# A change to a kernel

A Trainium2 kernel in Tile. Each change is traced through the code before it is run; then its result is given, and at the end why.

## The inputs

From the reference program:

~~~python
D_MODEL = 1024
BATCH = 1
SEQ = 1024
DEPTH = 1
HD = 64
QBLK = 128
A_GROUPS = 3
A_HEADS = 8
A_PATTERNS = ((128, 1), (512, 4), (2048, 16))
A_QKV_W = A_GROUPS * A_HEADS * HD
BRANCH_W = A_HEADS * HD
B_HEADS = 8
B_KV = 2
NSA_CMP_BLK = 32
NSA_CMP_STRIDE = 16
NSA_CMP_HIDDEN = 256
NSA_SEL_BLK = 64
NSA_N_SEL = 16
NSA_WINDOW = 512
C_HEADS = 8
C_KV = 2
C_WINDOW = 128
N_BRANCH = 3
DEEPNORM_ALPHA = (2 * DEPTH) ** 0.25
DEEPNORM_BETA = (8 * DEPTH) ** -0.25
LN_EPS = 1e-5
NEG = -1e30
FORCE_SCORE = 1e4
ATTN_SCALE = HD ** -0.5
IN_WIDTHS = (A_QKV_W, A_QKV_W, A_QKV_W, BRANCH_W,
             B_HEADS * HD, B_KV * HD, B_KV * HD, B_KV * HD, B_KV * HD, B_KV * HD, B_KV * HD,
             BRANCH_W, B_HEADS * 3,
             C_HEADS * HD, C_KV * HD, C_KV * HD, BRANCH_W,
             N_BRANCH * D_MODEL)
IN_COLS = sum(IN_WIDTHS)
kernel_name = "hybrid_dilated_nsa_swa_gated_deepnorm"
_drawn_inputs = setup_inputs
def setup_inputs(seed: int = 0) -> dict:
    key = jax.random.key(seed)
    ks = jax.random.split(key, 11)
    x = jax.random.normal(ks[0], (BATCH, SEQ, D_MODEL), jnp.float32)
    w_in = jax.random.normal(ks[1], (DEPTH, D_MODEL, IN_COLS), jnp.float32) * D_MODEL ** -0.5
    b_in = 0.02 * jax.random.normal(ks[2], (DEPTH, IN_COLS), jnp.float32)
    w_cmp1 = jax.random.normal(ks[3], (DEPTH, 2, NSA_CMP_BLK * HD, NSA_CMP_HIDDEN), jnp.float32) * (NSA_CMP_BLK * HD) ** -0.5
    w_cmp2 = jax.random.normal(ks[4], (DEPTH, 2, NSA_CMP_HIDDEN, HD), jnp.float32) * NSA_CMP_HIDDEN ** -0.5
    cmp_pos = 0.02 * jax.random.normal(ks[5], (DEPTH, 2, NSA_CMP_BLK, HD), jnp.float32)
    sinks = 0.5 * jax.random.normal(ks[6], (DEPTH, C_HEADS), jnp.float32)
    w_branch = jax.random.normal(ks[7], (DEPTH, N_BRANCH, BRANCH_W, D_MODEL), jnp.float32) * (BRANCH_W ** -0.5 * DEEPNORM_BETA)
    w_out = jax.random.normal(ks[8], (DEPTH, D_MODEL, D_MODEL), jnp.float32) * (D_MODEL ** -0.5 * DEEPNORM_BETA)
    ln_g = 1.0 + 0.02 * jax.random.normal(ks[9], (DEPTH, D_MODEL), jnp.float32)
    ln_b = 0.02 * jax.random.normal(ks[10], (DEPTH, D_MODEL), jnp.float32)
    return {"x": x, "w_in": w_in, "b_in": b_in, "w_cmp1": w_cmp1, "w_cmp2": w_cmp2,
            "cmp_pos": cmp_pos, "sinks": sinks, "w_branch": w_branch, "w_out": w_out,
            "ln_g": ln_g, "ln_b": ln_b}
def setup_inputs(seed=0):
    import zlib
    import numpy as np
    out = dict(_drawn_inputs(seed))
    spreads = {}
    factors = {'b_in': 8.0, 'cmp_pos': 64.0, 'sinks': 23.617, 'ln_g': 8.107, 'ln_b': 8.315}
    for name, (base, spread) in spreads.items():
        noise = np.random.default_rng([zlib.crc32(name.encode()), seed]).standard_normal(out[name].shape)
        drawn = base * np.exp(spread * noise) if base else spread * noise
        out[name] = __import__('jax').numpy.asarray(drawn.astype(out[name].dtype))
    for name, factor in factors.items():
        out[name] = (out[name] * factor).astype(out[name].dtype)
    return out
~~~

## The kernel

This version passes the check below. Parts that the changes do not touch are left out, as marked.

~~~python
from contextlib import ExitStack
import numpy as np
import concourse.bass as bass
import concourse.tile as tile
from concourse import mybir
from concourse._compat import with_exitstack
F32 = mybir.dt.float32
F32R = mybir.dt.float32r
AF = mybir.ActivationFunctionType
OP = mybir.AluOpType
PSUM = bass.MemoryType.PSUM
P = 128
S = 1024
D = 1024
KT = 8
NB = 8
BIG = 1.0e30
INIT = 3.0e38
ALPHA = 2.0 ** 0.25
EPS = 1e-5
SEL_W, CMP_W = 1024, 120
TILES = {}
# ... lines 23 to 41 left out
NT = _n
def _columns():
# ... lines 44 to 46 left out
    at = dict(zip(names, np.concatenate([[0], np.cumsum(w)[:-1]])))
    cols = np.zeros((NT, P), np.int64)
    i = np.arange(P)
    for key, n in TILES.items():
# ... lines 51 to 56 left out
        elif key[0] == "mg":
            cols[n] = at["mg"] + 1024 * key[1] + 128 * key[2] + i
        else:
            cols[n] = at[key[0]] + np.where(i < 64, 64 * key[1] + i, 64 * (key[1] + 4) + i - 64)
    return cols, at["bgate"] + np.arange(24)
def _constants():
    f = np.float32
    p = np.arange(P)[:, None]
    u = np.arange(SEL_W)[None, :]
    d = p + 896 - u
    sel = np.where(d >= 0, d, BIG).astype(f)
    v = np.arange(P)[None, :]
    far = np.where(v > p, p + 512 - v, BIG).astype(f)
    u = np.arange(CMP_W)[None, :]
    d = p - 16 * (u - 56) - 31
    cmp_ = np.where(d >= 0, d, BIG).astype(f)
    i, r = p % 32, p // 32
    v = np.arange(256)[None, :]
    d = i + 224 - v
    g1 = np.where((d >= 0) & (d <= 128), 4 * d, BIG).astype(f)
    g2 = np.where((d >= 0) & (d <= 512) & (d % 4 == 0), 4 * d, BIG).astype(f)
    d = 4 * i + r + 128 - v
    g0 = np.where((d >= 0) & (d <= 128), d, BIG).astype(f)
    d = p + 128 - v
    c = np.where((d >= 0) & (d <= 127), d, BIG).astype(f)
    ident = np.eye(P, dtype=f)
    rows = (p >= 31).astype(f)
    summ = ((np.arange(P)[:, None] % 32) == np.arange(24)[None, :]).astype(f)
    return np.concatenate([ident, rows, summ, sel, far, cmp_, g1, g2, g0, c], axis=1)
C_ID, C_ROW, C_SUM, C_SEL = 0, 128, 129, 153
C_A = C_SEL + SEL_W + P + CMP_W
C_C = C_A + 768
C_ALL = C_C + 256
B_STRIP = SEL_W + P + CMP_W
NG, NH, NE, NPS = 23, 30, 6, 4
LAG_MID, LAG_BACK = 3.0, 1.5
NWOP = 18
AHEAD = 2
NPR = 3
C_FIRST, B_FIRST = (0, 0), (5, 3)
A_FILL = {(0, 0): 1, (0, 2): 2, (0, 3): 3, (0, 4): 3, (0, 5): 1, (0, 6): 1, (0, 7): 1, (3, 5): 1}
TAP = None
def tap(name, ap):
    if TAP is not None:
        TAP(name, ap)
@with_exitstack
def trunk(ctx: ExitStack, tc: tile.TileContext, xt, x, w, wg, bt, bg, w1, w2, pos, sinks, wbr, wout,
          lng, lnb, const, out):
    nc = tc.nc
    a_slope = [float(2.0 ** (-8.0 * (i + 1) / 24)) for i in range(24)]
    b_slope = [float(2.0 ** -(i + 1)) for i in range(8)]
    cpool = ctx.enter_context(tc.tile_pool(name="cpool", bufs=1))
    dpsum = tc.tile_pool(name="psum", bufs=8, space=PSUM)
    psum = dpsum.__enter__()
    dram = ctx.enter_context(tc.tile_pool(name="dram", bufs=1, space=bass.MemoryType.DRAM))
    ident = cpool.tile([P, P], F32, name="ident")
    btile = cpool.tile([P, NT], F32, name="btile")
    sink = cpool.tile([P, 8], F32, name="sink")
    nsink = cpool.tile([P, 8], F32, name="nsink")
    gts = cpool.tile([P, 8, 24], F32, name="gts")
    rowm = cpool.tile([P, 1], F32, name="rowm")
    ydram = {}
    hdram = {}
    def load(dst, src):
        nc.sync.dma_start(out=dst, in_=src)
    def store(dst, src):
        nc.sync.dma_start(out=dst, in_=src)
    free = {"act": 0.0, "dve": 0.0, "pool": 0.0, "now": 0.0}
    def busy(e, us):
        free[e] = max(free[e], free["now"]) + us
    def pick(**us):
        e = min(us, key=lambda k: max(free[k], free["now"]) + us[k])
        busy(e, us[e])
        return e
    def width(ap):
        return int(np.prod(ap.shape[1:])) / 1000.0
    def evac_copy(o, i):
        n = width(i)
        if pick(act=0.05 + 0.84 * n, dve=0.07 + 1.04 * n) == "act":
            nc.scalar.copy(o, i)
        else:
            nc.vector.tensor_copy(o, i)
    def high(o, i):
        n = width(i)
        if pick(act=0.1 + 0.84 * n, dve=0.07 + 0.53 * n) == "act":
            nc.scalar.copy(o, i)
        else:
            nc.vector.tensor_copy(o, i)
    def combine(op, o, a, b):
        n = width(a)
        e = nc.gpsimd if pick(dve=0.07 + 1.04 * n, pool=0.1 + 2.2 * n) == "pool" else nc.vector
        e.tensor_tensor(o, a, b, op=op)
    def split(o_hi, o_lo, i):
        high(o_hi, i)
        combine(OP.subtract, o_lo, i, o_hi.bitcast(F32))
    def mm3(ps, hi, lo, mh, ml, first, last):
        n = len(mh)
        for k in range(n):
            h, l = hi[:, k * P:(k + 1) * P], lo[:, k * P:(k + 1) * P]
            nc.tensor.matmul(ps, h, mh[k], start=(first and k == 0), stop=False, skip_group_check=True)
            nc.tensor.matmul(ps, h, ml[k], start=False, stop=False, skip_group_check=True)
            nc.tensor.matmul(ps, l, mh[k], start=False, stop=(last and k == n - 1), skip_group_check=True)
    XOPS = ("b21", "t4", "b22", "t3", "t1", "t2", "b11")
    dpool = tc.tile_pool(name="dpool", bufs=2)
    dp = dpool.__enter__()
    xh, xl = {}, {}
    for o in XOPS:
        xh[o] = [dp.tile([P, 512], F32R, name=f"xh_{o}{j}", bufs=1) for j in range(4)]
        xl[o] = [dp.tile([P, 512], F32R, name=f"xl_{o}{j}", bufs=1) for j in range(4)]
    wgt = dp.tile([P, KT, 32], F32, tag="raw", name="wgt", bufs=2)
    load(wgt, wg)
    gsum = [psum.tile([P, 512], F32, tag="ps", name=f"gs{h}") for h in range(2)]
    for j in range(4):
        r1 = dp.tile([P, S], F32, tag="out", name=f"xr1{j}", bufs=5)
        r2 = dp.tile([P, S], F32, tag="out", name=f"xr2{j}", bufs=5)
        load(r1, xt[j])
        load(r2, xt[4 + j])
        for k, r in ((j, r1), (4 + j, r2)):
            for h in range(2):
                g = k % 4
                nc.tensor.matmul(gsum[h][32 * g:32 * g + 32], wgt[:, k], r[:, h * 512:(h + 1) * 512],
                                 start=(k < 4), stop=(k >= 4), skip_group_check=True, tile_position=(0, 32 * g))
        v = {"b11": r1[:, :512], "b21": r2[:, :512], "b22": r2[:, 512:]}
        b12 = r1[:, 512:]
        for o in ("t1", "t2", "t3", "t4"):
            v[o] = dp.tile([P, 512], F32, tag="st", name=f"x{o}{j}", bufs=4)
        def xsplit(o, j=j, v=v):
            nc.scalar.copy(xh[o][j], v[o])
            nc.vector.tensor_sub(xl[o][j], v[o], xh[o][j].bitcast(F32))
        xsplit("b11")
        nc.gpsimd.tensor_sub(v["t1"], b12, v["b11"])
        nc.gpsimd.tensor_sub(v["t2"], v["b22"], v["t1"])
        xsplit("t2")
        xsplit("t1")
        xsplit("b21")
        nc.gpsimd.tensor_sub(v["t3"], v["b22"], b12)
        nc.gpsimd.tensor_sub(v["t4"], v["b21"], v["t2"])
        xsplit("t3")
        xsplit("b22")
        xsplit("t4")
    load(btile, bt)
    def small_setup():
        load(ident, const[:, C_ID:C_ID + P])
        load(rowm, const[:, C_ROW:C_ROW + 1])
        load(sink, sinks.to_broadcast([P, 8]))
        nc.vector.tensor_scalar(nsink, sink, -1.0, None, op0=OP.mult)
    def gates_b():
        selm = dp.tile([P, 24], F32, tag="sel", name="selm", bufs=1)
        load(selm, const[:, C_SUM:C_SUM + 24])
        bgb = dp.tile([P, 24], F32, tag="sel2", name="bgb", bufs=1)
        load(bgb, bg.to_broadcast([P, 24]))
        gx = dp.tile([P, S], F32, tag="out", name="gx", bufs=5)
        for h in range(2):
            nc.scalar.copy(gx[:, h * 512:(h + 1) * 512], gsum[h])
        gp = psum.tile([P, 8, 24], F32, tag="ps", name="gp")
        for b in range(8):
            nc.tensor.matmul(gp[:, b], gx[:, b * P:(b + 1) * P], selm, start=(b == 0), stop=(b == 7),
                             skip_group_check=True)
        nc.vector.tensor_tensor(gts, gp, bgb[:, None, :].to_broadcast([P, 8, 24]), op=OP.add)
        nc.scalar.activation(gts, gts, AF.Tanh, scale=0.5)
        nc.vector.tensor_scalar(gts, gts, 0.5, 0.5, op0=OP.mult, op1=OP.add)
        nc.vector.tensor_scalar(gts[:, 0, 0:24:3], gts[:, 0, 0:24:3], rowm, None, op0=OP.mult)
    def stack(key, o):
        hi = [dp.tile([P, S], F32R, tag="out", name="hi", bufs=5) for s in range(2)]
        half_ = [(slice(0, 64), slice(64, 128)), (slice(64, 128), slice(0, 64))]
        if key[0] == "aq":
            def view(t):
                return t.rearrange("p (b i r) -> p b r i", b=8, r=4)
# ... lines 225 to 229 left out
        if key[0] in ("bq", "cq"):
            for s, (t, (a, b)) in enumerate(zip(hi, half_)):
                c = -0.125 / b_slope[key[1] + 4 * s]
                nc.scalar.mul(t[a], o[a], c)
                nc.vector.scalar_tensor_tensor(t[b], o[a], c, t[a].bitcast(F32), op0=OP.mult, op1=OP.subtract)
            return hi
        lo = [o.bitcast(F32R), dp.tile([P, S], F32R, tag="out", name="lo", bufs=5)]
# ... lines 237 to 244 left out
    def dense_pair(k1, k2, queue):
        n1, n2 = TILES[k1], TILES[k2]
        raw = dp.tile([P, 2, 1024], F32, tag="raw", name=f"w{n1}", bufs=2)
# ... lines 248 to 256 left out
        for o in ("s1", "s2", "s3", "s4"):
            v[o] = dp.tile([P, 512], F32, tag="st", name=f"{o}_{n1}", bufs=4)
        hi, lo = {}, {}
        def split(o):
            hi[o] = dp.tile([P, 512], F32R, tag="wop", name=f"h{o}_{n1}", bufs=NWOP)
            lo[o] = dp.tile([P, 512], F32R, tag="wop", name=f"l{o}_{n1}", bufs=NWOP)
            nc.scalar.copy(hi[o], v[o])
            nc.gpsimd.tensor_sub(lo[o], v[o], hi[o].bitcast(F32))
# ... lines 265 to 271 left out
        ps = [psum.tile([P, 512], F32, tag="ps", name=f"dn{n1}_{i}") for i in range(5)]
        tm = {o: dp.tile([P, 512], F32, tag="tm", name=f"{o}{n1}", bufs=6) for o in ("c1", "c2", "c5", "c3")}
        def prod(i, a, b, first, last):
            mm3(ps[i], hi[a], lo[a], xh[b], xl[b], first, last)
        o1 = dp.tile([P, S], F32, tag="out", name=f"o{n1}", bufs=5)
        o2 = dp.tile([P, S], F32, tag="out", name=f"o{n2}", bufs=5)
        def half(o, h, key, src):
            r = fold(key)
            if r > 1:
                return (o.rearrange("p (r c) -> p c r", r=r)[:, h * 512 // r:(h + 1) * 512 // r],
                        src.rearrange("p (c r) -> p c r", r=r))
            return o[:, h * 512:(h + 1) * 512], src
        prod(0, "a11", "b11", True, True)
        nc.scalar.copy(tm["c1"], ps[0])
        prod(1, "s2", "t2", True, True)
        nc.vector.tensor_add(tm["c2"], ps[1], tm["c1"])
        prod(2, "s1", "t1", True, True)
        nc.scalar.activation(tm["c5"], ps[2], AF.Identity, bias=b2, scale=1.0)
        prod(0, "a12", "b21", False, True)
        d, e = half(o1, 0, k1, ps[0])
        nc.scalar.activation(d, e, AF.Identity, bias=b1, scale=1.0)
        prod(3, "s3", "t3", True, True)
        nc.vector.tensor_add(tm["c3"], ps[3], tm["c2"])
        d, e = half(o2, 1, k2, tm["c3"])
        nc.gpsimd.tensor_add(d, e, half(o2, 1, k2, tm["c5"])[1])
        prod(2, "s4", "b22", False, True)
        d, e = half(o1, 1, k1, ps[2])
        nc.vector.scalar_tensor_tensor(d, e, b1, half(o1, 1, k1, tm["c2"])[1], op0=OP.add, op1=OP.add)
        prod(4, "a22", "t4", True, True)
        d, e = half(o2, 0, k2, ps[4])
        nc.vector.scalar_tensor_tensor(d, e, b2, half(o2, 0, k2, tm["c3"])[1], op0=OP.add, op1=OP.add)
        for k, o in ((k1, o1), (k2, o2)):
            if k[0] in ("bq", "cq") or k in ("bsk", "bwk", "ck") or k[0] in ("aq", "ak") and k[2] == 0:
                parts = stack(k, o)
                hdram[k] = [dram.tile([P, S], F32, name=f"h{TILES[k]}_{i}") for i in range(len(parts))]
# ... lines 307 to 309 left out
            if k[0] == "av" or k in ("bsv", "bwv", "cv"):
                v_ = dp.tile([P, 8, P], F32, tag="out", name="vt", bufs=5)
                to_tokens(o, v_)
                o = v_.rearrange("p a b -> p (a b)")
            elif k[0] == "mg":
                nc.scalar.activation(o, o, AF.Tanh, scale=0.5)
            elif k[0] in ("ag", "bg", "cg"):
                t_ = dp.tile([P, S], F32, tag="out", name="gt", bufs=5)
                nc.scalar.activation(t_, o, AF.Tanh, scale=0.5)
                nc.vector.scalar_tensor_tensor(t_, t_, 1.0, o, op0=OP.add, op1=OP.mult)
                o = t_
            hdram[k] = dram.tile([P, S], F32, name=f"h{TILES[k]}")
            queue.dma_start(out=hdram[k], in_=o)
    def fold(key):
        if key in ("bck", "bcv"):
            return 2
        return 4 if key[0] in ("aq", "ak", "av") and key[2] > 0 else 1
    def to_tokens(vt, v):
        for h in range(2):
            tp = psum.tile([P, 4, P], F32, tag="ps", name="tv")
            for j in range(4):
                nc.tensor.transpose(tp[:, j], vt[:, (4 * h + j) * P:(4 * h + j + 1) * P], ident)
            evac_copy(v[:, 4 * h:4 * h + 4], tp)
    kc = [cpool.tile([P, 64], F32R, name=f"kc{i}") for i in range(4)]
    vc = cpool.tile([63, 2, 64], F32, name="vc")
    btq = cpool.tile([P, NT], F32, name="btq")
    nc.vector.tensor_scalar(btq, btile, -0.125, None, op0=OP.mult)
    pairs = [(("mg", 0, 0), ("mg", 0, 1)), (("cq", 0), ("cq", 1)), (("cq", 2), ("cq", 3)), ("ck", "cv")]
    for p in (0, 2):
        for g in range(3):
            pairs += [((t, p, g), (t, p + 1, g)) for t in ("aq", "ak", "av")]
    pairs += [("bck", "bcv"), ("bsk", "bwk"), ("bsv", "bwv"), (("bq", 0), ("bq", 1)), (("bq", 2), ("bq", 3))]
    for br in "abc":
        pairs += [((br + "g", p), (br + "g", p + 1)) for p in (0, 2)]
    for b in range(3):
        pairs += [(("mg", b, d), ("mg", b, d + 1)) for d in range(0, 8, 2) if b or d]
    for i, (k1, k2) in enumerate(reversed(pairs)):
        dense_pair(k1, k2, nc.gpsimd if i == len(pairs) - 1 else nc.sync)
        if i == 0:
            small_setup()
# ... lines 350 to 354 left out
    def pool(name, **kw):
        pools[name] = tc.tile_pool(name=name, reuse_waits="tile", **kw)
        return pools[name].__enter__()
    def close(name):
        pools.pop(name).__exit__(None, None, None)
    psum = pool("apsum", bufs=2, space=PSUM)
    ap = pool("ab", bufs=2)
    def slot(name, dt=F32, shape=(P, 1024)):
        return ap.tile(list(shape), dt, tag="g", name=name, bufs=NG)
    def hslot(name, dt=F32, shape=(P, 512)):
        return ap.tile(list(shape), dt, tag="h", name=name, bufs=NH)
    def etile(n, name, i):
        return ap.tile([P, n], F32, tag=f"e{i}", name=name, bufs=NE)
    def small(n, tag):
        return ap.tile([P, n], F32, tag=tag, name=tag, bufs=8)
    def ps_s(shape, name):
        return psum.tile(shape, F32, tag="s", name=name, bufs=NPS)
    def ps_t(shape, name):
        return psum.tile(shape, F32, tag="tr", name=name, bufs=NPR)
    def ps_v(name):
        return psum.tile([P, 4, P], F32, tag="pv", name=name, bufs=8 - NPS - NPR)
    waiting = {"mid": [], "back": []}
    def drain(stage, left):
        q = waiting[stage]
        while q and sum(u[0] for u in q[1:]) >= left:
            u = q.pop(0)
            u[1 if stage == "mid" else 2]()
            if stage == "mid":
                waiting["back"].append(u)
                drain("back", LAG_BACK)
    def unit(us, front, mid, back):
        free["now"] += us
        front()
        waiting["mid"].append([us, mid, back])
        drain("mid", LAG_MID)
    def flush(n=0):
        while waiting["mid"] or waiting["back"]:
            q = waiting["mid" if waiting["mid"] else "back"]
            u = q.pop(0)
            if q is waiting["mid"]:
                u[1]()
                waiting["back"].append(u)
            else:
                u[2]()
            filled(n)
    def softmin(e, ps, strip, init, m, scale=1.0):
        busy("dve", 0.08 + 1.04 * width(e))
        nc.vector.tensor_tensor_reduce(e, ps, strip, scale, init, OP.add, OP.min, m)
    def expo(e, m, den):
        busy("act", 0.28 + 0.84 * width(e))
        nc.scalar.activation(e, e, AF.Exp, bias=m, scale=-1.0, accum_out=den)
    def scale_by(e, c):
        n = width(e)
        to = pick(dve=0.13 + 0.53 * n, pool=0.15 + 2.2 * n, act=0.19 + 0.84 * n)
        if to == "pool":
            nc.gpsimd.tensor_mul(e, e, c.to_broadcast(list(e.shape)))
        elif to == "dve":
            nc.vector.tensor_scalar(e, e, c, None, op0=OP.mult)
        else:
            nc.scalar.activation(e, e, AF.Copy, scale=c)
    def gated(key, pv, gate, cols, view=lambda t: t):
        n = cols.stop - cols.start
        h, c = divmod(cols.start, 512)
        y = hslot("y", shape=(P, n))
        busy("dve", 0.07 + 1.04 * n / 1000)
        nc.vector.tensor_mul(view(y), pv, view(gate))
        if (key, h) not in ydram:
            ydram[key, h] = dram.tile([P, 512], F32, name="y_%s%d_%d" % (*key, h))
        nc.gpsimd.dma_start(out=ydram[key, h][:, c:c + n], in_=y)
    def fetch(key, t):
        load(t if len(t.shape) == 2 else t.rearrange("p a b -> p (a b)"), hdram[key])
        return t
    def branch_steps(br, out_tile, halves=(0, 1), ahead=AHEAD):
        bi = "abc".index(br)
        yh, yl, wt = {}, {}, {}
        def prepare(h, d):
            if d == 0:
                for p in range(4):
                    yr = hslot(f"yr{br}{p}")
                    load(yr, ydram[(br, p), h])
                    yh[h, p] = hslot(f"yh{br}{p}", F32R)
                    yl[h, p] = hslot(f"yl{br}{p}", F32R)
                    split(yh[h, p], yl[h, p], yr)
            raw = hslot(f"wr{br}{d}")
            hi = hslot(f"wh{br}{d}", F32R)
            lo = hslot(f"wl{br}{d}", F32R)
            load(raw, wbr[bi, d])
            split(hi, lo, raw)
            th = hslot(f"th{br}{d}")
            load(th, hdram["mg", bi, d][:, h * 512:(h + 1) * 512])
            wt[h, d] = hi, lo, th
        def step(h, d):
            hi, lo, th = wt[h, d]
            ps = psum.tile([P, 512], F32, tag="s", name="dbr", bufs=NPS)
            mm3(ps, hi, lo, [yh[h, p] for p in range(4)], [yl[h, p] for p in range(4)], True, True)
            m = hslot(f"m{br}{d}")
            busy("dve", 0.6)
            nc.vector.scalar_tensor_tensor(m, th, 1.0, ps, op0=OP.add, op1=OP.mult)
            out_tile(h, d, m)
        todo = [(h, d) for h in halves for d in range(8)]
        steps = [(0, lambda: [prepare(*hd) for hd in todo[:ahead]])]
        for i, hd in enumerate(todo):
            steps.append((2.6, lambda i=i, hd=hd: ([prepare(*x) for x in todo[i + ahead:i + ahead + 1]], step(*hd))))
        return steps
    mdram = {}
    def merge_first(h, d, m):
        mdram[h, d] = dram.tile([P, 512], F32, name=f"m1_{h}{d}")
        store(mdram[h, d], m)
    def merge_add(h, d, m):
        t = hslot(f"ma{d}")
        load(t, mdram[h, d])
        combine(OP.add, m, m, t)
    def merge_next(h, d, m):
        merge_add(h, d, m)
        mdram[h, d] = dram.tile([P, 512], F32, name=f"m2_{h}{d}")
        store(mdram[h, d], m)
    fill = []
    def filled(n=1):
        for _ in range(n):
            if fill:
                us, step = fill.pop(0)
                step()
                free["now"] += us
                for q in waiting.values():
                    if q:
                        q[-1][0] += us
    def compress_steps(which):
        w1s, d = {}, {}
        def tmp(name):
            return hslot(f"{name}{which}")
        def loads():
            h = hdram["bck" if which == 0 else "bcv"]
            d["k2"] = [tmp(f"k2{s}") for s in range(2)]
            for s in range(2):
                for o in range(2):
                    load(d["k2"][s][64 * o:64 * o + 64], h[64 * s:64 * s + 64, 512 * o:512 * o + 512])
            d["pt"] = ap.tile([P, 16], F32, tag="pos", name=f"pos{which}", bufs=2)
            load(d["pt"], pos[which])
            for c in range(4):
                chunk(c)
        def chunk(c):
            w1s[c] = hslot(f"w1_{which}{c}", shape=(P, 2, 256))
            load(w1s[c], w1[which, c])
        def first(c):
            if c == 0:
                d["ph"] = ps_s([P, 256], f"ph{which}")
            if c + 4 < 8:
                chunk(c + 4)
            st = hslot("cst", shape=(P, 2, 128))
            for s in range(2):
                src = d["k2"][s][:, 2 * c:2 * c + 8 * 62 + 2]
                for j in range(2):
                    nc.vector.tensor_scalar(st[:, j, 63 * s:63 * s + 63], src[:, j:j + 8 * 62 + 1:8],
                                            d["pt"][:, 2 * c + j:2 * c + j + 1], None, op0=OP.add)
            for j in range(2):
                nc.tensor.matmul(d["ph"][:126], st[:, j, :126], w1s[c][:, j], start=(c == 0 and j == 0),
                                 stop=(c == 7 and j == 1))
        def gelu():
            x1, x2, th = [tmp(n)[:126, :256] for n in ("cx", "cx2", "cth")]
            nc.scalar.copy(x1, d["ph"][:126])
            nc.vector.tensor_mul(x2, x1, x1)
            nc.vector.tensor_scalar(x2, x2, 0.044715, 1.0, op0=OP.mult, op1=OP.add)
            nc.vector.tensor_mul(x2, x2, x1)
            nc.scalar.activation(th, x2, AF.Tanh, scale=float(np.sqrt(2.0 / np.pi)))
            nc.vector.scalar_tensor_tensor(x1, th, 1.0, x1, op0=OP.add, op1=OP.mult)
            d["x1"] = x1
            d["wt"] = tmp("cw2")[:, :128].rearrange("p (a b) -> p a b", a=2)
            load(d["wt"], w2[which])
        def turn():
            tp = ps_t([P, 2, 126], "xtp")
            for c in range(2):
                nc.tensor.transpose(tp[:, c], d["x1"][:, c * P:(c + 1) * P], ident[:126, :126])
            d["hT"] = tmp("chT")[:, :252].rearrange("p (a b) -> p a b", a=2)
            nc.vector.tensor_copy(d["hT"], tp)
        def second_k():
            hT, wt = d["hT"], d["wt"]
            po = ps_t([P, 64], "pkc")
            for s in range(2):
                for c in range(2):
                    nc.tensor.matmul(po[64 * s:64 * s + 64, :63], wt[:, c], hT[:, c, 63 * s:63 * s + 63],
                                     start=(c == 0), stop=(c == 1), skip_group_check=True)
            t = tmp("kct")[:, :64]
            nc.vector.memset(t, 0.0)
            nc.vector.tensor_scalar(t[:, :63], po[:, :63], 0.5, None, op0=OP.mult)
            for s in range(2):
                a, b = slice(64 * s, 64 * s + 64), slice(64 - 64 * s, 128 - 64 * s)
                for c in (a, b):
                    nc.vector.tensor_copy(kc[s][c], t[a])
                    nc.vector.tensor_sub(kc[2 + s][c], t[a], kc[s][a].bitcast(F32))
        def second_v():
            hT, wt = d["hT"], d["wt"]
            po = ps_t([63, 2, 64], "pvc")
            for s in range(2):
                for c in range(2):
                    nc.tensor.matmul(po[:, s], hT[:, c, 63 * s:63 * s + 63], wt[:, c],
                                     start=(c == 0 and s == 0), stop=(c == 1), skip_group_check=True)
            nc.vector.tensor_scalar(vc, po, 0.5, None, op0=OP.mult)
        return [(0, loads)] + [(1.0, lambda c=c: first(c)) for c in range(8)] + [
            (0, gelu), (0.3, turn), (0.3, second_v if which else second_k)]
    def a_load(p):
        t = {g: [fetch((x, p, g), slot(f"{x}{p}{g}")) for x in ("aq", "ak")] for g in (1, 2)}
        t[0] = [a_near(p, 0)]
        for g in range(3):
            t[g].append(fetch(("av", p, g), slot(f"av{p}{g}", shape=(P, 8, P))))
        return t
    def a_near(p, h):
        ts = [hslot(f"a0_{p}{h}{i}") for i in range(6)]
        for t, src in zip(ts, hdram["aq", p, 0] + hdram["ak", p, 0]):
            load(t, src[:, h * 512:(h + 1) * 512])
        return [t.bitcast(F32R) for t in ts]
    def a_attention(p, t):
        strips = []
        for s in range(2):
            st = slot(f"ast{p}{s}", shape=(P, 768))
            h = 2 * p + s
            for i, g in enumerate((1, 2, 0)):
                nc.vector.tensor_scalar(st[:, 256 * i:256 * i + 256],
                                        con_a[:, 256 * i:256 * i + 256],
                                        a_slope[8 * g + h], None, op0=OP.mult)
            strips.append(st)
        u_, st = fetch(("ag", p), slot(f"ag{p}")), {}
        for b in range(NB):
            if b == 2:
                t[0].insert(1, a_near(p, 1))
            unit(1.6 + 0.1 * b, *a_unit(p, b, t, strips, u_, st))
            filled(A_FILL.get((p, b), 0))
    def a_unit(p, b, t, strips, gate, st):
        v0, (q1, k1, v1), (q2, k2, v2) = t[0][-1], t[1], t[2]
        v1, v2 = [v.rearrange("p (r c) d -> p r c d", r=4) for v in (v1, v2)]
        gb, bl = divmod(b, 4)
        nch = gb + 1
        wid = 32 * (b + 1)
        n0 = 256 if b else 128
        npad = nch * P
        n1 = 2 * nch
# ... lines 590 to 668 left out
    def stacked(key, s, h):
        t = hslot(f"{key[0]}{key[1]}{s}{h}")
        load(t, hdram[key][s][:, h * 512:(h + 1) * 512])
        return t.bitcast(F32R)
    def keys(key, first=None):
        n = 64 if first else 0
        ts = [slot(f"{key}{i}", shape=(P, 1024 + n)) for i in range(4)]
        for i, t in enumerate(ts):
            load(t[:, n:n + 1024], hdram[key][i])
            if first:
                nc.vector.tensor_copy(t[:, :n].bitcast(F32R), first[i])
        return [t.bitcast(F32R) for t in ts]
    def values(key):
        return fetch(key, slot(key, shape=(P, 8, P)))
    def scores(pss, qs, ks, b, c0, n):
        bl = slice(b % 4 * P, b % 4 * P + P)
        for s in range(2):
            for i in range(2):
                nc.tensor.matmul(pss[s], qs[s][:, bl], ks[2 * i + s][:, c0:c0 + n], start=(i == 0), stop=(i == 1))
    def halves(br, us, unit_of, first):
        for h in range(2):
            if (br, h) == ("b", 1):
                fill.extend(first_b)
            for pp in range(2):
                ps = (2 * pp, 2 * pp + 1)
                qs, gates = {}, {}
                for p in ps:
                    qs[p] = [stacked((br + "q", p), 0, h)]
                    gates[p] = hslot(f"{br}g{p}{h}")
                    qs[p].append(stacked((br + "q", p), 1, h))
                for p in ps:
                    load(gates[p], hdram[br + "g", p][:, h * 512:(h + 1) * 512])
                state = {}
                for b in range(4 * h, 4 * h + 4):
                    for p in ps:
                        n, i = 16, 8 * pp + 2 * (b % 4) + p % 2
                        if br == "c":
                            n, i = 32, 16 * h + i
                        if i >= first[h]:
                            filled(-(-len(fill) // (n - i)))
                        unit(us(b), *unit_of(p, b, qs[p], gates, state))
    def turned(state, b, s, c, w):
        g = c // w
        if (b, s, g) not in state:
            state[b, s, g] = (slot if w == 4 else hslot)("pt", shape=(P, w, 2, P))
        return state[b, s, g]
    def products(state, b, p, vs, w, br, gates):
        if p % 2 == 0:
            return
        if b % 2 == 0:
            state["pv"] = ps_v("pv").rearrange("p (q b) n -> p q b n", q=2)
        pv = state["pv"]
        for j, (v, n) in enumerate(vs):
            for s in range(2):
                nc.tensor.matmul(pv[64 * s:64 * s + 64, :, b % 2], v[s], state[b, s, j // w][:n, j % w],
                                 start=(j == 0), stop=(j == len(vs) - 1), skip_group_check=True)
        if b % 2 == 1:
            c = b % 4 // 2 * 256
            for i in range(2):
                q = p - 1 + i
                gated((br, q), pv[:, i].rearrange("p b n -> p (b n)"), gates[q][:, c:c + 256],
                      slice((b - 1) * P, (b + 1) * P))
    def b_unit(p, b, qs, gates, state):
        nsel = (b + 1) * P
        near = min(b + 1, 4) * P
        far = P if b >= 4 else 0
        tot = near + far + 64
        so, co = 896 - 128 * b, P + 56 - 8 * b
# ... lines 737 to 739 left out
        def front():
            mn = [small(3, "mn") for s in range(2)]
            for s in range(2):
                u["e1"].append(etile(nsel, "be1", 0))
                u["e2"].append(etile(tot, "be2", 1))
            sl = [b_slope[p + 4 * s] for s in range(2)]
            for c, c1 in zip(cut, cut[1:]):
                ps = [ps_s([P, 512], "bs1") for s in range(2)]
                scores([x[:, :c1 - c] for x in ps], qs, kse, b, c, c1 - c)
                for s in range(2):
# ... lines 750 to 754 left out
                    softmin(u["e1"][s][:, i - 64:c1 - 64], ps[s][:, i - c:c1 - c], con_b[:, so + i - 64:so + c1 - 64],
                            mn[s][:, 1:2] if c else INIT, mn[s][:, 1:2], sl[s])
            ps = [ps_s([P, 512], "bs2") for s in range(2)]
            scores([x[:, :near] for x in ps], qs, kwi, b, (b + 1) * P - near, near)
# ... lines 759 to 777 left out
        def mid():
            nfar = (near + far) // P
            for s in range(2):
                e1, e2 = u["e1"][s], u["e2"][s]
                units = [(e1, j, P) for j in range(b + 1)] + [(e2, j, P) for j in range(nfar)] + [(e2, nfar, 64)]
                for u0 in range(0, len(units), 4):
                    us = units[u0:u0 + 4]
                    tp = ps_t([P, 4, P], "btp")
                    for j, (e, k, n) in enumerate(us):
                        nc.tensor.transpose(tp[:n, j], e[:, k * P:k * P + n], ident)
                    pt = turned(state, b, s, u0, 4)[:, :, p % 2]
                    nf = sum(n == P for _, _, n in us)
                    if nf:
                        evac_copy(pt[:, :nf], tp[:, :nf])
                    if nf < len(us):
                        evac_copy(pt[:64, nf], tp[:64, nf])
        def back():
            vs = [vse[:, j] for j in range(b + 1)]
            vs += [vwi[:, b + 1 - near // P + j] for j in range(near // P)]
            vs += [vwi[:, b - 4]] if far else []
            vs = [([v[:, :64], v[:, 64:]], P) for v in vs] + [([vc[:, 0], vc[:, 1]], 63)]
            products(state, b, p, vs, 4, "b", gates)
        return front, mid, back
    def c_unit(p, b, qs, gates, state):
        n = 256 if b else 128
        nk = n // P
        u = {}
        def front():
            mn, den, rc = small(2, "mn"), small(2, "den"), small(2, "rc")
            ps = [ps_s([P, 256], "cs") for s in range(2)]
            u["e"] = [etile(257, "ce", s) for s in range(2)]
            scores([x[:, :n] for x in ps], qs, kc_, b, (b + 1) * P - n, n)
            for s in range(2):
                h = p + 4 * s
                nc.gpsimd.tensor_copy(u["e"][s][:, n:n + 1], nsink[:, h:h + 1])
                softmin(u["e"][s][:, :n], ps[s][:, :n], con_c[:, 256 - n:256], nsink[:, h:h + 1], mn[:, s:s + 1],
                        b_slope[h])
                expo(u["e"][s][:, :n + 1], mn[:, s:s + 1], den[:, s:s + 1])
            nc.vector.reciprocal(rc, den)
            for s in range(2):
                scale_by(u["e"][s][:, :n], rc[:, s:s + 1])
        def mid():
            tp = ps_t([P, 2, 2, P], "ctp")
            for s in range(2):
                for j in range(nk):
                    nc.tensor.transpose(tp[:, s, j], u["e"][s][:, j * P:(j + 1) * P], ident)
            for s in range(2):
                evac_copy(turned(state, b, s, 0, 2)[:, :nk, p % 2], tp[:, s, :nk])
        def back():
            vs = [vcc[:, b + 1 - nk + j] for j in range(nk)]
            products(state, b, p, [([v[:, :64], v[:, 64:]], P) for v in vs], 2, "c", gates)
        return front, mid, back
    wo, ms = [], {}
    def out_weights():
        for k in range(KT):
            w, hi, lo = slot(f"wo{k}"), slot(f"woh{k}", F32R), slot(f"wol{k}", F32R)
            load(w, wout[k])
            split(hi, lo, w)
            wo.append((hi, lo))
    def merged(h, d, m):
        ms[h, d] = hslot(f"mh{h}{d}", F32R), hslot(f"ml{h}{d}", F32R)
        split(*ms[h, d], m)
    def merge_last(h, d, m):
        merge_add(h, d, m)
        merged(h, d, m)
    def block_out(b):
        h, cm = b // 4, slice(b % 4 * P, b % 4 * P + P)
        c = slice(b * P, (b + 1) * P)
        xr, sq = etile(1024, f"xres{b}", 0), etile(1024, f"sq{b}", 0)
        load(xr, x[c, :])
        nc.scalar.mul(xr, xr, ALPHA)
        mu, v_ = small(5, "mu"), small(4, "vv")
        for i in range(2):
            ch = slice(i * 512, (i + 1) * 512)
            ps = ps_s([P, 512], "do")
            for k in range(KT):
                (mh, ml), (hi, lo) = ms[h, k], wo[k]
                nc.tensor.matmul(ps, mh[:, cm], hi[:, ch], start=(k == 0), stop=False)
                nc.tensor.matmul(ps, mh[:, cm], lo[:, ch], start=False, stop=False)
                nc.tensor.matmul(ps, ml[:, cm], hi[:, ch], start=False, stop=(k == KT - 1))
            nc.vector.scalar_tensor_tensor(xr[:, ch], ps, 0.25, xr[:, ch], op0=OP.mult, op1=OP.add,
                                           accum_out=mu[:, i:i + 1])
        nc.vector.tensor_add(mu[:, 2:3], mu[:, 0:1], mu[:, 1:2])
        nc.vector.tensor_scalar(mu[:, 3:4], mu[:, 2:3], -1.0 / D, None, op0=OP.mult)
        nc.scalar.activation(sq, xr, AF.Square, bias=mu[:, 3:4], scale=1.0, accum_out=mu[:, 4:5])
        nc.vector.tensor_scalar(v_[:, 0:1], mu[:, 4:5], 1.0 / D, EPS, op0=OP.mult, op1=OP.add)
        nc.scalar.activation(v_[:, 1:2], v_[:, 0:1], AF.Sqrt)
        nc.vector.reciprocal(v_[:, 2:3], v_[:, 1:2])
        nc.vector.scalar_tensor_tensor(v_[:, 3:4], v_[:, 0:1], v_[:, 2:3], v_[:, 1:2], op0=OP.mult, op1=OP.add)
        nc.vector.reciprocal(v_[:, 0:1], v_[:, 3:4])
        nc.vector.tensor_scalar(v_[:, 1:2], v_[:, 0:1], 2.0, None, op0=OP.mult)
        nc.vector.tensor_scalar(xr, xr, mu[:, 3:4], v_[:, 1:2], op0=OP.add, op1=OP.mult)
        nc.vector.tensor_mul(sq, xr, gb)
        nc.gpsimd.tensor_add(sq, sq, bb)
        nc.sync.dma_start(out=out[c, :], in_=sq)
    con_a = slot("con_a", shape=(P, 768))
    load(con_a, const[:, C_A:C_A + 768])
    t = a_load(0)
    fill += compress_steps(0) + compress_steps(1)
    a_attention(0, t)
    con_c = ap.tile([P, 256], F32, name="con_c", bufs=1)
    load(con_c, const[:, C_C:C_C + 256])
    con_f = ap.tile([P, P + CMP_W], F32, name="con_f", bufs=1)
    load(con_f, const[:, C_SEL + SEL_W:C_SEL + B_STRIP])
    for p in range(1, 4):
        a_attention(p, a_load(p))
    kc_, vcc = keys("ck"), values("cv")
    fill += branch_steps("a", merge_first)
    halves("c", lambda b: 0.9, c_unit, C_FIRST)
    con_b = slot("con_b")
    load(con_b, const[:, C_SEL:C_SEL + SEL_W])
    kse, kwi = keys("bsk", kc), keys("bwk")
    vse, vwi = values("bsv"), values("bwv")
    fill += branch_steps("c", merge_next)
    first_b, last_b = branch_steps("b", merge_next, (0,)), branch_steps("b", merge_last, (1,), 2)
    halves("b", lambda b: 0.7 + 0.35 * 2 * (min(b + 1, 5) + b + 1), b_unit, B_FIRST)
    flush()
    filled(99)
    out_weights()
    gb, bb = slot("lng"), slot("lnb")
    load(gb, lng.to_broadcast([P, D]))
    load(bb, lnb.to_broadcast([P, D]))
    for d in range(8):
        m = hslot(f"m{d}")
        load(m, mdram[0, d])
        merged(0, d, m)
    for b in range(4):
        block_out(b)
    fill += last_b
    filled(99)
    for b in range(4, 8):
        block_out(b)
    close("ab")
    close("apsum")
def build(arrays):
    import concourse.bacc as bacc
    nc = bacc.Bacc("TRN2", target_bir_lowering=False, num_devices=1)
    args = [nc.dram_tensor(f"in_{n}", a.shape, mybir.dt.from_np(a.dtype), kind="ExternalInput").ap()
            for n, a in arrays.items()]
    out = nc.dram_tensor("out_0", (S, D), F32, kind="ExternalOutput").ap()
    with tile.TileContext(nc, schedule_with_timeline_sim=True) as tc:
        trunk(tc, *args, out)
    return nc
def layout(inputs):
    g = {k: np.asarray(v) for k, v in inputs.items()}
    x = np.ascontiguousarray(g["x"][0])
    cols, gate = _columns()
    w_in, b_in = g["w_in"][0], g["b_in"][0]
    perm = np.concatenate([np.where(np.arange(P) < 64, 64 * p + np.arange(P), 64 * (p + 3) + np.arange(P))
                           for p in range(4)])
    wbr = np.stack([g["w_branch"][0, 0], g["w_branch"][0, 1][perm], g["w_branch"][0, 2][perm]])
    a = {
        "xt": np.ascontiguousarray(x.T).reshape(KT, P, S),
        "x": x,
        "w": np.ascontiguousarray(w_in[:, cols].reshape(KT, P, NT, P).transpose(2, 1, 0, 3)).reshape(NT, P, KT * P),
        "wg": np.pad(w_in[:, gate].reshape(KT, P, 24).transpose(1, 0, 2), ((0, 0), (0, 0), (0, 8))),
        "bt": np.ascontiguousarray(b_in[cols].T),
        "bg": b_in[gate].reshape(1, 24),
        "w1": np.ascontiguousarray(g["w_cmp1"][0].reshape(2, 8, 2, P, 256).transpose(0, 1, 3, 2, 4)),
        "w2": np.ascontiguousarray(g["w_cmp2"][0].reshape(2, 2, P, 64).transpose(0, 2, 1, 3)),
        "pos": np.ascontiguousarray(g["cmp_pos"][0].reshape(2, 16, P).transpose(0, 2, 1)),
        "sinks": g["sinks"].reshape(1, 8),
        "wbr": np.ascontiguousarray(wbr.reshape(3, 4, P, 8, P).transpose(0, 3, 2, 1, 4)).reshape(3, 8, P, 512),
        "wout": np.ascontiguousarray(g["w_out"][0].reshape(KT, P, D)),
        "lng": g["ln_g"].reshape(1, D),
        "lnb": g["ln_b"].reshape(1, D),
        "const": _constants(),
    }
    return {k: np.ascontiguousarray(v) for k, v in a.items()}
def kernel(**inputs):
    from concourse.bass_utils import run_bass_kernel_spmd
    arrays = layout(inputs)
    nc = build(arrays)
    r = run_bass_kernel_spmd(nc, [{f"in_{n}": a for n, a in arrays.items()}], core_ids=[0])
    return np.asarray(r.results[0]["out_0"]).reshape(1, S, D)
~~~

## The check

Each version is built for the chip and then run in the instruction-level simulator with its race detector on. The run must end, and the outputs must be finite and agree with the reference within bounds. A version can fail by a data race, a semaphore race, a deadlock, NaN or inf, wrong values, a read of memory that it has not written, or a refusal by the build. The simulator fills memory that was never written with NaN and refuses most reads of bytes that still belong to an earlier tile. Tile gives a tile its slot at its first write; tiles of one tag take their slots in the order in which the code first writes them, while other ready work may be reordered; a deadlock over slots is found when the kernel is built.

## Change 1, to the kernel above

~~~diff
--- before.py
+++ after.py
@@ -95,6 +95,7 @@
 NPR = 3
 C_FIRST, B_FIRST = (0, 0), (5, 3)
 A_FILL = {(0, 0): 1, (0, 2): 2, (0, 3): 3, (0, 4): 3, (0, 5): 1, (0, 6): 1, (0, 7): 1, (3, 5): 1}
+T_FILL = ((0, 1), (1, 1), (1, 2), (2, 2))
 TAP = None
 def tap(name, ap):
     if TAP is not None:
@@ -840,15 +841,16 @@
     def merge_last(h, d, m):
         merge_add(h, d, m)
         merged(h, d, m)
-    def block_out(b):
+    late = []
+    def block_out(b, n=(0, 0)):
         h, cm = b // 4, slice(b % 4 * P, b % 4 * P + P)
         c = slice(b * P, (b + 1) * P)
+        halves_ = [slice(i * 512, (i + 1) * 512) for i in range(2)]
         xr, sq = etile(1024, f"xres{b}", 0), etile(1024, f"sq{b}", 0)
         load(xr, x[c, :])
         nc.scalar.mul(xr, xr, ALPHA)
         mu, v_ = small(5, "mu"), small(4, "vv")
-        for i in range(2):
-            ch = slice(i * 512, (i + 1) * 512)
+        for i, ch in enumerate(halves_):
             ps = ps_s([P, 512], "do")
             for k in range(KT):
                 (mh, ml), (hi, lo) = ms[h, k], wo[k]
@@ -857,19 +859,23 @@
                 nc.tensor.matmul(ps, ml[:, cm], hi[:, ch], start=False, stop=(k == KT - 1))
             nc.vector.scalar_tensor_tensor(xr[:, ch], ps, 0.25, xr[:, ch], op0=OP.mult, op1=OP.add,
                                            accum_out=mu[:, i:i + 1])
+            filled(n[i])
         nc.vector.tensor_add(mu[:, 2:3], mu[:, 0:1], mu[:, 1:2])
         nc.vector.tensor_scalar(mu[:, 3:4], mu[:, 2:3], -1.0 / D, None, op0=OP.mult)
         nc.scalar.activation(sq, xr, AF.Square, bias=mu[:, 3:4], scale=1.0, accum_out=mu[:, 4:5])
+        nc.vector.scalar_tensor_tensor(xr, xr, mu[:, 3:4], gb, op0=OP.add, op1=OP.mult)
         nc.vector.tensor_scalar(v_[:, 0:1], mu[:, 4:5], 1.0 / D, EPS, op0=OP.mult, op1=OP.add)
         nc.scalar.activation(v_[:, 1:2], v_[:, 0:1], AF.Sqrt)
         nc.vector.reciprocal(v_[:, 2:3], v_[:, 1:2])
         nc.vector.scalar_tensor_tensor(v_[:, 3:4], v_[:, 0:1], v_[:, 2:3], v_[:, 1:2], op0=OP.mult, op1=OP.add)
         nc.vector.reciprocal(v_[:, 0:1], v_[:, 3:4])
         nc.vector.tensor_scalar(v_[:, 1:2], v_[:, 0:1], 2.0, None, op0=OP.mult)
-        nc.vector.tensor_scalar(xr, xr, mu[:, 3:4], v_[:, 1:2], op0=OP.add, op1=OP.mult)
-        nc.vector.tensor_mul(sq, xr, gb)
-        nc.gpsimd.tensor_add(sq, sq, bb)
-        nc.sync.dma_start(out=out[c, :], in_=sq)
+        for ch in halves_ if b == NB - 1 else [slice(0, D)]:
+            nc.vector.scalar_tensor_tensor(sq[:, ch], xr[:, ch], v_[:, 1:2], bb[:, ch], op0=OP.mult, op1=OP.add)
+            late.append((out[c, ch], sq[:, ch]))
+    def leave(n=0):
+        while len(late) > n:
+            store(*late.pop(0))
     con_a = slot("con_a", shape=(P, 768))
     load(con_a, const[:, C_A:C_A + 768])
     t = a_load(0)
@@ -901,12 +907,14 @@
         m = hslot(f"m{d}")
         load(m, mdram[0, d])
         merged(0, d, m)
+    fill += last_b
     for b in range(4):
-        block_out(b)
-    fill += last_b
+        block_out(b, T_FILL[b])
     filled(99)
+    leave(1)
     for b in range(4, 8):
         block_out(b)
+        leave(0 if b == 7 else 1)
     close("ab")
     close("apsum")
 def build(arrays):
~~~

### Trace

1. Hunks in order.
- `T_FILL` is added: per block, two counts for `filled`.
- `block_out` gains `n`, `halves_` and the list `late`. `filled(n[i])` follows each half, touching tags `h` (NH = 30) and PSUM `s` (NPS = 4).
- The layer-norm tail is rewritten on `xr`, `sq` (tag `e0`, NE = 6), `mu`, `v_`, `gb`, `bb`. The GpSimd add and the direct store go. `leave` issues the stores.
- `fill += last_b` moves ahead of blocks 0 to 3, and `leave` calls are placed.

2. Arithmetic. Old: (xr − mean)·rstd·g + b. New: `xr = (xr + mu[:, 3:4]) * gb`, then `sq = xr * v_[:, 1:2] + bb`. The product is the same up to rounding. The Square on ScalarE reads `xr` before the VectorE overwrite in trace order, and Tile tracks that write-after-read. Operands are fp32 in SBUF, starting at partition 0, each with one pointer scalar, on VectorE. For b = 7, `out[c, ch]` is a [128, 512] slice with contiguous rows. Values and operands are sound.

3. Fill counts. `last_b` holds 9 steps: prepare(0, 1), then steps 0 to 7, and step i runs prepare(i+2) first. `T_FILL` sums to 1 + 2 + 3 + 4 = 10, and `if fill:` absorbs the tenth call.
- Block 0: prepare, after half 1.
- Block 1: s0, s1.
- Block 2: s2, then s3 and s4.
- Block 3: s5 and s6, then s7.

All `ms[1, d]` exist before block 4. `ydram[("b", p), 1]` and `mdram[1, d]` were written by `flush()` and `filled(99)` earlier.

4. PSUM tag `s`. Each `do` tile is evacuated before `filled`, and each `dbr` tile is read in its own step. No tile is held across later allocations, so four slots suffice.

5. Tag `e0`, 6 slots, two per block. Does deferring the stores starve it? `xr0` to `xr2` are released after their last VectorE op. `sq0` to `sq2` are held until `leave(1)`, after block 3.
- Before block 3, three slots are held. `xr3` and `sq3` make five.
- `leave(1)` stores sq0 to sq2. Block 4 then holds `sq3`, `xr4`, `sq4`.
- Block 7 appends two entries, and `leave(0)` stores sq6 and both halves of sq7.

If any free slot may be taken, the peak is 5 of 6. Under a strict rotation, `xr3` takes the slot of `xr0`, but `sq3` would take that of `sq0`. The store of `sq0` depends only on block 0's compute, and ready work may be reordered, so it can issue earlier. No cycle arises either way.

6. Tag `h`, 30 slots. Does the interleaving overfill it? All 16 tiles of `ms[0, 0..7]` are read in both halves of every block 0 to 3. They stay live until the last `do` group of block 3. In the old order they were released before `last_b` began.

First-write order follows the code. Everything written after block 3 half 1 (s7) may wait for that release. Everything up to s6 is traced ahead of it, so the question is whether block 3 half 1 can run without those steps finishing.

7. Counts by hand, with base 16.
- prepare(0): `yh`/`yl` × 4 = 8 long-lived, giving 24. Each `yr` is transient. `wr` is transient, and `wh`, `wl`, `th` give 27.
- prepare(1): `wr` 28, `wh` 29, `wl` 30, `wr` released 29, `th` 30.
- s0 starts with prepare(2): `raw` `wr2` is tile 31.

The slots of `wh0` and `wl0` free only when the `mm3` of step 0 has run. That matmul reads `wt[1, 0]` and `yh`/`yl`, and writes PSUM only, so it does not need prepare(2). Being ready, it can be reordered ahead. This frees 2, giving 28.

8. Continuing in first-write order. `wr2` 29, `wh2` 30. `wl2` needs `mm3` of step 1, which frees `wh1` and `wl1`: 28, then `wl2` 29, `wr2` released 28, `th2` 29. Next `m0` 30, and its write reads `th0`, released: 29. `ma0` 30, released after the add: 29. `mh0` 30.

`ml0` needs slot 31 while `m0` is still live for the subtract. `mm3` of step 2 can run, since `wh2` and `wl2` are written and a third `s` bank is available. It frees 2: 28, then `ml0` 29, `m0` released 28.

Live now: 16 + 8 + `th1` + `th2` + `mh0` + `ml0` = 28.

9. s1. `wr3` 29, `wh3` 30, and `wl3` needs another slot while `wr3` is live. `th1` is released only by the write of `m1`, which comes later in first-write order. `yh`/`yl` live until step 7, and `ms[1, 0]` until block 7. The only tiles left to release are the 16 of `ms[0, *]`.

10. Can blocks 1 to 3 run ahead and free them? They allocate nothing in `h`. They do need `s` slots, whose first writes are ordered by the code: do0a, do0b, do1a, dbr0, do1b, dbr1, do2a, dbr2, do2b, dbr3, dbr4, do3a, dbr5, dbr6, do3b.
- `do3a` and `do3b` come after `dbr3`.
- The first write of `dbr3` reads `lo` = `wl3` in its first k (third matmul). Its first matmul needs only `wh3`, so `dbr3` can get a slot and start.
- `dbr4` needs `wh4`, which is written after `wl3`, `th3`, `m1` in `h` order.

So `do3a` waits on `dbr4`, `dbr4` on `wh4`, and `wh4` on `wl3`. `wl3` waits on a free `h` slot, and that slot waits on `do3b`. The cycle closes. Banks also stay taken: `dbr1` and `dbr2` are held until `m1` and `m2` are written.

11. Cross-check by totals, independent of scheduling detail. When `dbr6` is first written, ahead of `do3b`, `wh6` exists. In `h` order `wh6` is written in s4, after the whole of s3. So `ms[1, 0..3]` (8 tiles) are written, beside 16 of `ms[0]` and 8 of `yh`/`yl`. That is 32 before `wh6` itself, against `NH` = 30. No schedule satisfies this.

The old order peaked at 8 + 14 + working tiles with `ms[0]` gone, and `NH` is unchanged by the diff.

12. Remaining places. Tags `mu` and `vv` have 8 slots and short lives. Each output row block is stored once, and the halves of block 7 are disjoint. The removed GpSimd add carried no wait that is needed elsewhere. The left-out lines of `a_unit` and `b_unit` precede `flush()` and do not decide this.

13. Weighing. The arithmetic, operands, `e0` and output stores close. The `h` tag needs more than 32 live tiles against 30 slots before `do3b` may be written, and only `do3b` frees `ms[0]`. This holds on every schedule and is met at build time, ahead of any simulation. The expected result is a deadlock over slots, found when the kernel is built.

Verdict before the run: it deadlocks (chance of passing: 4 in 100).

### Result

The version deadlocked.

~~~text
DeadlockException: Deadlock detected!
Tile wlb3_15665 (needed by I-15668, InstTensorTensor from kernel.py::149) is waiting for a slot of tag 'h' of pool 'ab' (bufs=30); all of that tag's slots are held by mh00_15420, mh01_15426, mh02_15432, mh03_15438, mh04_15444, mh05_15450, mh06_15456, mh07_15462, mh10_15633, ml00_15421, ml01_15427, ml02_15433, ml03_15439, ml04_15445, ml05_15451, ml06_15457, ml07_15463, ml10_15634, thb1_15562, thb2_15613, whb3_15664, wrb3_15663, yhb0_15526, yhb1_15532, yhb2_15538, yhb3_15544, ylb0_15527, ylb1_15533, ylb2_15539, ylb3_15545.
If the tiles on a line above must be live at the same time, raise bufs= for their tag or give some of them another tag.
  line 958, in kernel: nc = build(arrays)
  line 926, in build: with tile.TileContext(nc, schedule_with_timeline_sim=True) as tc:
~~~

## Trying a fix

Steps 9 to 11 found it: `wlb3` waits on tag `h`, `bufs=30`, held by 16 `mh0*`/`ml0*`, 8 `yhb*`/`ylb*`, `mh10`, `ml10`, `thb1`, `thb2`, `whb3`, `wrb3`. `ms[0]` needs other room: five spare `g` slots hold ten halves, six idle `e1` slots the rest.

~~~diff
--- before.py
+++ after.py
@@ -837,5 +837,11 @@
             wo.append((hi, lo))
     def merged(h, d, m):
-        ms[h, d] = hslot(f"mh{h}{d}", F32R), hslot(f"ml{h}{d}", F32R)
+        if h == 0 and d < 5:
+            t = slot(f"ms{d}", F32R)
+            ms[h, d] = t[:, :512], t[:, 512:]
+        elif h == 0:
+            ms[h, d] = tuple(ap.tile([P, 512], F32R, tag="e1", name=f"m{x}{h}{d}", bufs=NE) for x in "hl")
+        else:
+            ms[h, d] = hslot(f"mh{h}{d}", F32R), hslot(f"ml{h}{d}", F32R)
         split(*ms[h, d], m)
     def merge_last(h, d, m):
~~~

Without `ms[0]`, tag `h` peaks near 28 of 30 in trace order. Tag `g` holds 16 `wo` tiles, `gb`, `bb` and five new ones, exactly 23; `e1` holds exactly six, and its 704-column `be2` already covers 512. No pool grows. The risks are the zero spare slots in both tags, a left-out user that lives longer than thought, and a fault in the rewritten tail hidden so far. A pass is likely. Chance of passing: 88 in 100.

The patched version passed the check.

The pass bears out that `h` lacked room while the 16 `ms[0]` tiles lay in it; the patched version was not run on a chip. That no left-out user keeps a `g` or `e1` slot too long rests on the pass, not on printed lines. It cures the fault: `T_FILL`, the moved `fill += last_b` and the deferred stores stay whole. The `ms[0]` tiles now wait for slots of `g` and `e1` instead of `h`. It gives up the spare slots, since `g` now fills all 23 and `e1` all six. Smaller counts in `T_FILL` are another place to mend, untested. The `g` and `e1` moves were not tried separately.

## Why change 1 failed

The rule that decides the case is the check's own: tiles of one tag are first written in code order, so a release that must wait, through one tag's order, for a tile's first write cannot supply the slot that this first write, or a tile which this first write needs, waits for in another tag. Before the change `last_b` stood after block 3, so the `ms[0]` tiles could free without any of its steps. The refusal comes in `build`.

On a chip. The build stops while the instructions are being ordered, so no program exists and nothing reaches a chip.

The trace in hindsight. Step 9 decided it: step 8's count of 28 plus `wr3` and `wh3` gives the message's 30 holders. Step 11's 32 recounts correctly.

Step 3 is false that `mdram[1, d]` was "written by `flush()` and `filled(99)`": the "c" steps that last write it all drain inside `halves("b", ...)` at h = 0, by i = 15.

Step 4's "No tile is held across later allocations" is false: each `dbr` is held until its `m` gets an `h` slot, as step 10 notes.

Step 10's "The first write of `dbr3` reads `lo`" is false, as its next sentence shows: `mm3` starts with a matmul on `hi`. The cycle does not rest on it.

The patched version keeps `late` and `leave` and builds, which bears out step 5's finding that `e0` closes. No second fault showed.

To carry over. When a change interleaves deferred steps into a loop whose inputs live in the same pool tag, count that tag's live tiles in first-write order up to the last read of those inputs. Check whether that read waits, through another tag's order, on a tile that still needs a slot.
